# A change to a kernel

A Trainium2 kernel in Tile. Each change is traced through the code before it is run; then its result is given, and at the end why.

## The inputs

From the reference program:

~~~python
D_MODEL = 1024
BATCH = 1
SEQ = 1024
DEPTH = 2
N_MIXERS = 2
N_ATT_LAYERS = (DEPTH + 1) // N_MIXERS
N_HGRN_LAYERS = DEPTH // N_MIXERS
HEAD_DIM = 64
N_Q_HEADS = D_MODEL // HEAD_DIM
N_KV_HEADS = N_Q_HEADS // 4
GROUP = N_Q_HEADS // N_KV_HEADS
Q_DIM = N_Q_HEADS * HEAD_DIM
KV_DIM = N_KV_HEADS * HEAD_DIM
WINDOW = 128
ATT_BLOCK = 128
ROPE_DIM = HEAD_DIM // 4
ROPE_THETA = 500000.0
HGRN_EXPAND = 128
HGRN_HEADS = D_MODEL // HGRN_EXPAND
HGRN_KEY = HGRN_EXPAND
HGRN_VAL = D_MODEL // HGRN_HEADS
HGRN_KW = HGRN_HEADS * HGRN_KEY
HGRN_VW = HGRN_HEADS * HGRN_VAL
HGRN_IN_DIM = 3 * HGRN_KW + 2 * HGRN_VW
HGRN_CHUNK = 64
D_FF = -(-8 * D_MODEL // (3 * 256)) * 256
PLE_DIM = 256
ALPHA = (2 * DEPTH) ** 0.25
BETA = (8 * DEPTH) ** -0.25
LN_EPS = 1e-5
kernel_name = 'hybrid_swa_hgrn2_deepnorm_encoder'
_drawn_inputs = setup_inputs
def setup_inputs(seed: int = 0) -> dict:
    key = jax.random.key(seed)
    ks = jax.random.split(key, 17)
    f32 = jnp.float32
    D = D_MODEL
    def nrm(k, shape, scale):
        return jax.random.normal(k, shape, f32) * scale
    return {
        'x': nrm(ks[0], (BATCH, SEQ, D), 1.0),
        'p': nrm(ks[1], (DEPTH, BATCH, SEQ, PLE_DIM), 1.0),
        'att_w_qkv': nrm(ks[2], (N_ATT_LAYERS, D, Q_DIM + 2 * KV_DIM), D ** -0.5),
        'att_sink': nrm(ks[3], (N_ATT_LAYERS, N_Q_HEADS), 0.5),
        'att_w_o': nrm(ks[4], (N_ATT_LAYERS, Q_DIM, D), BETA * Q_DIM ** -0.5),
        'hgrn_w_in': nrm(ks[5], (N_HGRN_LAYERS, D, HGRN_IN_DIM), D ** -0.5),
        'hgrn_lb_logits': nrm(ks[6], (DEPTH, 2, HGRN_KW), 0.1),
        'hgrn_norm_g': 1.0 + nrm(ks[7], (N_HGRN_LAYERS, HGRN_VAL), 0.01),
        'hgrn_w_o': nrm(ks[8], (N_HGRN_LAYERS, HGRN_VW, D), BETA * HGRN_VW ** -0.5),
        'ln_mix_g': 1.0 + nrm(ks[9], (DEPTH, D), 0.01),
        'ln_mix_b': nrm(ks[10], (DEPTH, D), 0.01),
        'ffn_w_in': nrm(ks[11], (DEPTH, D, 2 * D_FF), D ** -0.5),
        'ffn_w_out': nrm(ks[12], (DEPTH, D_FF, D), BETA * D_FF ** -0.5),
        'ln_ffn_g': 1.0 + nrm(ks[13], (DEPTH, D), 0.01),
        'ln_ffn_b': nrm(ks[14], (DEPTH, D), 0.01),
        'ple_w_gate': nrm(ks[15], (DEPTH, D, D), D ** -0.5),
        'ple_w_proj': nrm(ks[16], (DEPTH, PLE_DIM, D), BETA * PLE_DIM ** -0.5),
    }
def setup_inputs(seed=0):
    import zlib
    import numpy as np
    out = dict(_drawn_inputs(seed))
    spreads = {}
    factors = {'att_sink': 8.0,
     'hgrn_lb_logits': 8.0,
     'hgrn_norm_g': 8.0,
     'ln_mix_g': 3.869,
     'ln_mix_b': 3.806,
     'ln_ffn_g': 3.998,
     'ln_ffn_b': 3.699}
    for name, (base, spread) in spreads.items():
        noise = np.random.default_rng([zlib.crc32(name.encode()), seed]).standard_normal(out[name].shape)
        drawn = base * np.exp(spread * noise) if base else spread * noise
        out[name] = jnp.asarray(drawn.astype(out[name].dtype))
    for name, factor in factors.items():
        out[name] = (out[name] * factor).astype(out[name].dtype)
    return out
~~~

## The kernel

This version passes the check below. Parts that the changes do not touch are left out, as marked.

~~~python
import math
import numpy as np
import concourse.bass as bass
from concourse import mybir
F32 = mybir.dt.float32
F32R = mybir.dt.float32r
U8 = mybir.dt.uint8
AF = mybir.ActivationFunctionType
ALU = mybir.AluOpType
PSUM = bass.MemoryType.PSUM
P = 128
S = 1024
D = 1024
KT = D // P
HALF = 512
NB = S // P
NQ, NKV, HD = 16, 4, 64
DFF = 2816
FT = DFF // P
NH = 8
ALPHA = math.sqrt(2.0)
EPS = 1e-5
FP = FT // 2
KH = KT // 2
AHEAD = 4
NA = 4
ORDER = [1, 2, 6, 7, 4, 5, 3]
def build(tc, xT, pT, wqkv, watt_o, whg, wvh, whg_o, wfi, wfo, wpg, wpp, sink, lbl, ngd, lnp,
# ... lines 29 to 31 left out
    def f32(ap):
        return ap.bitcast(F32)
    def view(tile, offset, dims):
        base = tile[:]
        return bass.AP(tensor=base.tensor, offset=offset, ap=[list(base.ap[0])] + [list(d) for d in dims])
    with (
        tc.tile_pool(name="const", bufs=1) as cp,
        tc.tile_pool(name="acts", bufs=48) as ap_,
        tc.tile_pool(name="wts", bufs=1) as wp,
        tc.tile_pool(name="tmp", bufs=1) as tp,
        tc.tile_pool(name="mmps", bufs=3, space=PSUM) as mp,
        tc.tile_pool(name="kept", bufs=1, space=bass.MemoryType.DRAM) as dp,
    ):
        idn = cp.tile([P, P], F32, name="idn")
        onef = cp.tile([P, P], F32, name="onef")
        dve.memset(onef, 1.0 / D)
        ones = cp.tile([P, P], F32R, name="ones")
        dve.tensor_copy(ones, onef)
        eps = cp.tile([P, 1], F32, name="eps")
        dve.memset(eps, EPS)
        lnt = cp.tile([P, 2, 2, 2, KT], F32, name="lnt")
        def A(name, dt=F32):
            return ap_.tile([P, HALF], dt, tag="a", name=name)
        def T(tag, name, bufs=2, dt=F32):
            return tp.tile([P, HALF], dt, tag=tag, bufs=bufs, name=name)
        def MM(name):
            return mp.tile([P, HALF], F32, tag="mm", name=name)
        def split(hi, lo, src, eng=None):
            act.copy(hi, src)
            (eng or dve).tensor_tensor(lo, src, f32(hi), op=ALU.subtract)
        def load_w(src, shape, name, eng=None):
            raw = wp.tile([P, 4 * P], F32, tag="raw", bufs=3, name=f"r_{name}")
            n = shape[0] * shape[1]
            sync.dma_start(raw[:, :n], src)
            hl = wp.tile([P, 2, 4 * P], F32R, tag="hl", bufs=5, name=f"w_{name}")
            split(hl[:, 0, :n], hl[:, 1, :n], raw[:, :n], eng)
            v = hl[:, :, :n].rearrange("p c (k m) -> p c k m", k=shape[0])
            return v[:, 0], v[:, 1]
        def chunks(nk):
            n = -(-nk // 4)
            return [(nk * i // n, nk * (i + 1) // n) for i in range(n)]
        def load_tile(w, m, nk, name, k0=0, eng=None):
            r = []
            for a, b in chunks(nk):
                e = eng[(a > 0) % len(eng)] if isinstance(eng, list) else eng
                wh, wl = load_w(w[m, :, (k0 + a) * P:(k0 + b) * P], (b - a, P), f"{name}_{m}_{a}", e)
                r += [(wh[:, i], wl[:, i]) for i in range(b - a)]
            return r
        def load_v(src, name, eng=None):
            r = []
            for a in range(0, KT, 2):
                wh, wl = load_w(src(a), (2, 2 * P), f"{name}{a}", eng)
                r += [(wh[:, i], wl[:, i]) for i in range(2)]
            return r
        def D_(tag):
            return dp.tile([P, HALF], F32, tag=tag, name=tag)
        plan, ready, at, begun = [], [], [0], [0]
        def will(key, fn, *args):
            plan.append((key, fn, args, None))
        def will2(key, begin, fn):
            plan.append((key, fn, (), begin))
        def fetch_w():
            if at[0] < len(plan):
                while begun[0] < min(at[0] + 3, len(plan)) and (begun[0] <= at[0] or plan[begun[0]][3]):
                    if plan[begun[0]][3]:
                        plan[begun[0]][3]()
                    begun[0] += 1
                key, fn, args, _ = plan[at[0]]
                ready.append((key, fn(*args)))
                at[0] += 1
        def take_w(*key, ahead=1):
            if not ready:
                fetch_w()
            k, w = ready.pop(0)
            assert k == key, (k, key)
            while len(ready) < ahead and at[0] < len(plan) and (not ready or plan[at[0]][3]):
                fetch_w()
            return w
        fx = {}
        def pair_of(raw, name, eng=None):
            hl = wp.tile([P, 2, HALF], F32R, tag="hl", bufs=5, name=name)
            split(hl[:, 0], hl[:, 1], raw, eng)
            return hl[:, 0], hl[:, 1]
        def blocks(hl):
            return [(hl[0][:, k * P:(k + 1) * P], hl[1][:, k * P:(k + 1) * P]) for k in range(4)]
        def get(src):
            raw = A("wraw")
            sync.dma_start(raw, src)
            return raw
        def sums(a, b, c, d):
            s3 = A("s3")
            pool.tensor_tensor(s3, a, c, op=ALU.subtract)
            pool.tensor_tensor(c, c, d, op=ALU.add)
            pool.tensor_tensor(a, c, a, op=ALU.subtract)
            pool.tensor_tensor(b, b, a, op=ALU.subtract)
            return s3, c, a, b
        def ffn_plan(li):
            steps = []
            def step(key, begin, fn):
                steps.append((key, begin or (lambda: None), fn))
            def w_src(f, c):
                return wfi[li][f, :, c * HALF:(c + 1) * HALF]
            def one(key, src):
                box = []
                step(key, lambda: box.append(get(src)), lambda: blocks(pair_of(box.pop(), "w1")))
            def head(f, st):
                def load():
                    st["r"] = [get(w_src(g, c)) for g in (f, FT + f) for c in range(2)]
                def first():
                    return blocks(pair_of(st["r"][0], "wp1"))
                def second():
                    r = blocks(pair_of(st["r"][1], "wp2"))
                    a11, a12, a21, a22 = st["r"]
                    st["a22"] = a22
                    st["s3"] = s3 = A("s3")
                    pool.tensor_tensor(s3, a11, a21, op=ALU.subtract)
                    tmp = A("s1")
                    pool.tensor_tensor(tmp, a21, a22, op=ALU.add)
                    st["s1"] = tmp
                    pool.tensor_tensor(a11, tmp, a11, op=ALU.subtract)
                    st["s2"] = a11
                    return r
                return load, first, second
            def mid_tail(f, st):
                def s4():
                    a12 = st["r"][1]
                    pool.tensor_tensor(a12, a12, st["s2"], op=ALU.subtract)
                    st["s4"] = a12
                    return blocks(pair_of(st["s2"], "wp6"))
                m = [(("w", f, 6), None, s4),
                     (("w", f, 5), None, lambda: blocks(pair_of(st["s1"], "wp5"))),
                     (("w", f, 7), None, lambda: blocks(pair_of(st["s3"], "wp7")))]
                t = [(("w", f, 4), None, lambda: blocks(pair_of(st["a22"], "wp4"))),
                     (("w", f, 3), None, lambda: blocks(pair_of(st["s4"], "wp3")))]
                return m, t
            for f in range(NA):
                one(("w", f, 1), w_src(f, 0))
                one(("w", f, 2), w_src(f, 1))
            tails = {}
            for f in range(FT):
                st = {}
                load, first, second = head(f, st)
                m, t = mid_tail(f, st)
                if f < NA:
                    def both(load=load, m=m, st=st):
                        load()
                        a11, a12, a21, a22 = st["r"]
                        st["a22"] = a22
                        st["s3"] = s3 = A("s3")
                        pool.tensor_tensor(s3, a11, a21, op=ALU.subtract)
                        st["s1"] = s1 = A("s1")
                        pool.tensor_tensor(s1, a21, a22, op=ALU.add)
                        pool.tensor_tensor(a11, s1, a11, op=ALU.subtract)
                        st["s2"] = a11
# ... lines 186 to 194 left out
            def out_src(p, k):
                if p == 1:
                    return wfo[li][2 * k, :, :HALF]
                if p == 2:
                    return wfo[li][2 * k + 1, :, :HALF]
                if p == 4:
                    return wfo[li][2 * k + 1, :, HALF:]
                return fx["sums"][p, k]
            for p in ORDER:
                for k in range(FP):
                    box = []
                    def begin(p=p, k=k, box=box):
                        box.append(get(out_src(p, k)))
                        box.append(get(fx["kept"][p, k]))
                    def fin(p=p, k=k, box=box):
                        w = blocks(pair_of(box[0], "wo", pool if p not in (7,) else None))
                        hl = fx["pool"].tile([P, 2, HALF], F32R, tag="x", bufs=16, name="hs")
                        split(hl[:, 0], hl[:, 1], box[1])
                        return w, (hl[:, 0], hl[:, 1])
                    step(("o", p, k), begin, fin)
            return steps
        def plan_all():
            def qkv(i):
                will(("qkv", i), load_tile, wqkv, i, KT, "qkv", 0, [dve,pool])
            def vatt():
                will(("v",), load_v, lambda a: wqkv[10 + a // 4, :, (a % 4) * 2 * P:(a % 4 + 2) * 2 * P], "v")
            for i in (8, 9):
                qkv(i)
            vatt()
            for i in range(8):
                qkv(i)
            vatt()
            for i in (8, 9, *range(8)):
                qkv(i)
            for h in range(2):
                for m in range(KT):
                    will(("ao", m), load_tile, watt_o, m, KT, "ao", 0, None if h else [dve, pool])
            def ffn(li):
                for key, begin, fn in ffn_plan(li):
                    will2(key, begin, fn)
                for h in range(2):
                    for m in range(KT):
                        will(("pp", m), load_tile, wpp[li], m, 2, "pp")
                        will(("pg", m), load_tile, wpg[li], m, KT, "pg")
            def z(i, n):
                will(("z", i, n), load_tile, whg, i * NH + n, KT, "hz", 0, pool)
            def load(n):
                if n % 2 == 0:
                    will(("hv", n // 2), load_v, lambda a: wvh[n // 2, :, a * 2 * P:(a + 2) * 2 * P], "hv", pool)
                for i in (1, 2, 0):
                    z(i, n)
            ffn(0)
            load(0)
            for n in range(NH):
                load(n)
                if n > 1:
                    z(3, n - 2)
                if n + 1 < NH:
                    load(n + 1)
                if n > 0:
                    z(3, n - 1)
                if n + 1 == NH:
                    z(3, n - 1)
            z(3, NH - 1)
            z(3, NH - 1)
            for h in range(2):
                for m in range(KT):
                    will(("ho", m), load_tile, whg_o, m, KT, "ho")
            ffn(1)
        def mm3(ps, w, x, start, stop, free=False):
            pe.matmul(ps, lhsT=w[0], rhs=x[0], start=start, stop=False, skip_group_check=free)
            pe.matmul(ps, lhsT=w[0], rhs=x[1], start=False, stop=False, skip_group_check=free)
            pe.matmul(ps, lhsT=w[1], rhs=x[0], start=False, stop=stop, skip_group_check=free)
        def chain(*gens):
            for g in gens:
                yield from g
        def lin_steps(w, xs, ps):
            for k, (wk, xk) in enumerate(zip(w, xs)):
                mm3(ps, wk, xk, k == 0, k == len(xs) - 1)
                if k % 2:
                    yield
        def lin(w, xs, name):
            ps = MM(name)
            yield from lin_steps(w, xs, ps)
            return ps
        def weave(main, side, ratio=1):
            due = 0.0
            for _ in main:
                due += ratio
                while due >= 1:
                    next(side, None)
                    due -= 1
            drain(side)
        def drain(gen):
            for _ in gen:
                pass
        def new_x(y, name):
            hi, lo = A(f"xh_{name}", F32R), A(f"xl_{name}", F32R)
            split(hi, lo, y, pool)
            return hi, lo
        def sum_in(s, y, m, yprev, eng=None):
            if m == 1:
                (eng or dve).tensor_tensor(s, yprev, y, op=ALU.add)
            elif m > 1:
                (dve if m == KT - 1 else eng or dve).tensor_tensor(s, s, y, op=ALU.add)
        def average(ps, one, src):
            hi, lo = T("t0", "avh", dt=F32R), T("t1", "avl", dt=F32R)
            split(hi, lo, src)
            pe.matmul(ps, lhsT=one, rhs=hi, start=True, stop=False)
            pe.matmul(ps, lhsT=one, rhs=lo, start=False, stop=True)
        def combine(Y, k):
            a, b, c, d = Y[k][0], Y[k][1], Y[k + KH][0], Y[k + KH][1]
            def keep(t, eng):
                hl = fx["pool"].tile([P, 2, HALF], F32R, tag="x", bufs=16, name="xc")
                split(hl[:, 0], hl[:, 1], t, eng)
                return hl[:, 0], hl[:, 1]
# ... lines 311 to 316 left out
            fx["x"][5].append(keep(t1, dve))
            fx["x"][7].append(keep(t3, dve))
            yield
            fx["x"][4].append(keep(t4, pool))
            hi, lo = A("xh22", F32R), A("xl22", F32R)
            split(hi, lo, d, dve)
            fx["x"][3].append((hi, lo))
            for m in (k, k + KH):
                for h in range(2):
                    sync.dma_start(fx["y"][m, h], Y[m][h])
            yield
        def layer_norm(ys, s, li, which, X, h, Y=None, bank=None):
            yield
            yield
            mu = (bank or MM)("mu")
            average(mu, ones, s)
            v = T("to", "v")
            for m in range(KT):
                dve.tensor_tensor(ys[m], ys[m], mu, op=ALU.subtract)
                if m == 0:
                    act.activation(v, ys[m], AF.Square)
                else:
                    sq = T("t0", "sq")
                    act.activation(sq, ys[m], AF.Square)
                    (pool if m % 2 else dve).tensor_tensor(v, v, sq, op=ALU.add)
                yield
            yield
            yield
            var = (bank or MM)("var")
            average(var, ones, v)
            rs = T("t1", "rs")
            act.activation(rs, var, AF.Sqrt, bias=eps[:, 0:1])
            for part in (rs[:, :HALF // 2], rs[:, HALF // 2:]):
                dve.reciprocal(part, part)
                yield
            mixed = which == 0 and h == 1
            for m in [m + i for m in range(KH) for i in (0, KH)] if mixed else range(KT):
                dve.tensor_tensor(ys[m], ys[m], rs, op=ALU.mult)
                act.activation(ys[m], ys[m], AF.Identity, bias=lnt[:, li, which, 1, m:m + 1],
                               scale=lnt[:, li, which, 0, m:m + 1])
                if not mixed:
                    X[m][h] = new_x(ys[m], f"{li}{which}{m}{h}")
                elif m >= KH:
                    yield from combine(Y, m - KH)
                yield
        def attention(X, Y):
            with (
                tc.tile_pool(name="qp", bufs=1) as qp,
                tc.tile_pool(name="aps", bufs=1, space=PSUM) as aps,
            ):
                am = qp.tile([P, 3 * P], F32, bufs=1, name="am")
                snk = qp.tile([P, 4, 4], F32, name="snk")
                rt = {}
                def rope_tab(h):
                    rt[h] = [T("to", f"rt{i}{h}") for i in range(2)]
                    for i in range(2):
                        sync.dma_start(rt[h][i], rope[h, :, i])
                perm = [(i + 8) % 16 if i < 16 else i for i in range(32)]
                def rotate(ps, h, hi, lo):
                    sw = T("t0", "sw")
                    dve.stream_shuffle(sw, ps, perm)
                    pool.tensor_tensor(sw, sw, rt[h][1], op=ALU.mult)
                    a = T("t1", "ra")
                    dve.tensor_tensor(a, ps, rt[h][0], op=ALU.mult)
                    dve.tensor_tensor(a, a, sw, op=ALU.add)
                    split(hi, lo, a, pool)
                Kt = [[None, None], [None, None]]
                Km = [None, None]
                V = [None] * NB
                Q = [[None, None], [None, None]]
                def xs(h):
                    return [X[k][h] for k in range(KT)]
                def k_proj(h):
                    for j in range(2):
                        ps = yield from lin(take_w("qkv", 8 + j), xs(h), "kps")
                        Kt[j][h] = (A(f"kh{j}{h}", F32R), A(f"kl{j}{h}", F32R))
                        rotate(ps, h, *Kt[j][h])
                def k_mid():
                    for j in range(2):
                        Km[j] = (A(f"kmh{j}", F32R), A(f"kml{j}", F32R))
                        for i in range(2):
                            pool.tensor_copy(Km[j][i][:, :2 * P], f32(Kt[j][0][i][:, 2 * P:]))
                            pool.tensor_copy(Km[j][i][:, 2 * P:], f32(Kt[j][1][i][:, :2 * P]))
                def q_proj(j, h):
                    Q[j][h] = (qp.tile([P, 4, HALF], F32R, tag="q", bufs=8, name=f"qh{j}{h}"),
                               qp.tile([P, 4, HALF], F32R, tag="q", bufs=8, name=f"ql{j}{h}"))
                    for t in range(4):
                        ps = yield from lin(take_w("qkv", 4 * j + t), xs(h), "qps")
                        rotate(ps, h, Q[j][h][0][:, t], Q[j][h][1][:, t])
# ... lines 406 to 423 left out
                def scores(b, j):
# ... lines 425 to 433 left out
                    mx = tp.tile([P, 2, 4], F32, tag="mx", bufs=3, name="mx")
                    early = j == 0 and b < 3
                    if early:
                        pq = [qp.tile([P, 4, HALF], F32, tag="q", bufs=8, name=f"pq{r}") for r in range(2)]
# ... lines 438 to 440 left out
                    for t in range(4):
                        yield
                        sp = [aps.tile([P, 3 * P], F32, tag="s", bufs=2, name=f"s{i}") for i in range(2)]
# ... lines 444 to 454 left out
                    ng = tp.tile([P, 2, 4], F32, tag="ng", bufs=2, name="ng")
                    dve.tensor_scalar_mul(ng, mx, -1.0)
                    es = tp.tile([P, 2, 4], F32, tag="es", bufs=2, name="es")
                    dve.tensor_tensor(es, sk, mx, op=ALU.subtract)
                    act.activation(es, es, AF.Exp)
                    den = tp.tile([P, 2, 4], F32, tag="den", bufs=2, name="den")
# ... lines 461 to 471 left out
                def values(b, j, kbs, ss):
# ... lines 473 to 476 left out
                    def add_in(r, i, kb, ph, pl):
                        vt = V[kb][:, 2 * j + r].rearrange("p c d -> p (c d)")
                        pe.matmul(op, lhsT=vt, rhs=ph, start=i == 0, stop=False)
                        pe.matmul(op, lhsT=vt, rhs=pl, start=False, stop=i == n - 1)
                        if i == n - 1:
                            d_, s_ = (slice(0, 64), slice(64, 128)) if r == 0 else (slice(64, 128), slice(0, 64))
                            act.copy(of[d_], op[s_])
                            dve.tensor_tensor(of[d_], of[d_], op[d_], op=ALU.add)
                    for r in range(2):
                        for i, kb in enumerate(kbs):
                            yield
                            tps = aps.tile([P, HALF], F32, tag="pt", bufs=2, name="tps")
# ... lines 489 to 492 left out
                            if i == 0:
                                op = aps.tile([P, HALF], F32, tag="o", bufs=1, name="o")
# ... lines 495 to 511 left out
                def both(a, b):
                    live = [a, b]
                    while live:
                        for g in list(live):
                            if next(g, 0) == 0:
                                live.remove(g)
                        yield
                seen = set()
                def groups(gs):
                    prev = None
                    for g in gs:
                        box = []
                        def first(g=g, box=box):
                            box.append((yield from scores(*g)))
                        if prev is None:
# ... lines 527 to 572 left out
        def ffn_ple(li, X, Y, pend):
            with (
                tc.tile_pool(name="hp", bufs=16) as hp,
                tc.tile_pool(name="fps", bufs=5, space=PSUM) as fps,
            ):
                fx["pool"] = hp
                fx["y"] = {(m, h): D_(f"y{m}{h}") for m in range(KT) for h in range(2)}
                fx["kept"] = {(p, k): D_(f"h{p}_{k}") for p in ORDER for k in range(FP)}
                fx["sums"] = {(p, k): D_(f"w{p}_{k}") for p in (3, 5, 6, 7) for k in range(FP)}
                xs = fx["x"] = {p: [] for p in (3, 4, 5, 6, 7)}
                xs[1] = [X[k][0] for k in range(KH)]
                xs[2] = [X[k + KH][0] for k in range(KH)]
                u1s, g0s = {}, {}
                lag = []
                def bank(name):
                    return fps.tile([P, HALF], F32, tag="f", name=name)
                def times(ps, f, p, start):
                    w = take_w("w", f, p, ahead=AHEAD)
                    for k in range(KH):
                        mm3(ps, w[k], xs[p][k], start and k == 0, k == KH - 1, True)
                        if k % 2:
                            yield
                def early(f):
                    x = bank("xa")
                    yield from times(x, f, 1, True)
                    u1 = u1s[f] = A("u1")
                    act.copy(u1, x)
                    z = bank("za")
                    yield from times(z, f, 2, True)
                    g0s[f] = g0 = A("g0")
                    dve.tensor_tensor(g0, u1, z, op=ALU.add)
                    act.activation(g0, g0, AF.Silu)
                def head(f, st):
                    x = st["x"] = bank("x")
                    yield from times(x, f, 1, True)
                    u1 = T("t0", "u1")
                    act.copy(u1, x)
                    z = MM("z")
                    yield from times(z, f, 2, True)
                    g0 = st["g0"] = A("g0")
                    dve.tensor_tensor(g0, u1, z, op=ALU.add)
# ... lines 614 to 618 left out
                    def out(t):
                        if u1 is None:
                            act.copy(t, x)
                        else:
                            dve.tensor_tensor(t, u1, x, op=ALU.add)
# ... lines 624 to 630 left out
                def tail(f, st):
                    x, z, u2, u3 = (st[n] for n in ("x", "z", "u2", "u3"))
                    yield from times(x, f, 4, False)
                    if f in u1s:
                        up = T("to", "up")
                        dve.tensor_tensor(up, u1s[f], x, op=ALU.add)
                        h0 = g0s[f]
                        dve.tensor_tensor(h0, h0, up, op=ALU.mult)
                    else:
                        h0 = st["g0"]
                        act.activation(h0, h0, AF.Silu)
                        dve.tensor_tensor(h0, h0, x, op=ALU.mult)
                    yield from times(z, f, 3, False)
                    h1 = A("h1")
                    dve.tensor_tensor(h1, u2, z, op=ALU.add)
                    act.activation(h1, h1, AF.Silu)
                    dve.tensor_tensor(h1, h1, u3, op=ALU.mult)
                    st["h"] = h0, h1
                def spill(k, sa, sb):
                    (a, b), (c, d) = sa["h"], sb["h"]
                    t3, t2, t4 = A("th3"), A("th2"), A("th4")
                    pool.tensor_tensor(t3, d, b, op=ALU.subtract)
                    pool.tensor_tensor(b, b, a, op=ALU.subtract)
                    pool.tensor_tensor(t2, d, b, op=ALU.subtract)
                    pool.tensor_tensor(t4, c, t2, op=ALU.subtract)
                    lag.append([(fx["kept"][p, k], t) for p, t in zip(ORDER, (a, c, t2, t3, t4, b, d))])
                def w_sums(k):
                    e, o = wfo[li][2 * k], wfo[li][2 * k + 1]
                    a, b, c, d = get(e[:, :HALF]), get(o[:, :HALF]), get(e[:, HALF:]), get(o[:, HALF:])
                    s3, s1, s2, s4 = sums(a, b, c, d)
                    lag.append([(fx["sums"][p, k], t) for p, t in ((7, s3), (5, s1), (6, s2), (3, s4))])
                def store(n=0):
                    while len(lag) > n:
                        for dst, src in lag.pop(0):
                            sync.dma_start(dst, src)
                def matmuls_in():
                    sts = {}
                    for f in range(FT):
                        st = sts[f] = {}
                        if f >= NA:
                            yield from head(f, st)
                        if f:
                            yield from tail(f - 1, sts[f - 1])
                        store()
                        yield from mid(f, st)
                        if f % 2 == 0 and f:
                            spill(f // 2 - 1, sts.pop(f - 2), sts.pop(f - 1))
                        elif f % 2:
                            w_sums(f // 2)
                    yield from tail(FT - 1, sts[FT - 1])
                    store()
                    spill(FP - 1, sts[FT - 2], sts[FT - 1])
                    store()
                def matmuls_out():
                    s = {}
                    for m in range(KT):
                        for h in range(2):
                            Y[m][h] = A(f"y{m}{h}")
                    for m0, h in ((0, 0), (0, 1), (KH, 1), (KH, 0)):
                        for m in range(m0, m0 + KH):
                            sync.dma_start(Y[m][h], fx["y"][m, h])
                    xb, zb = [], []
                    def done(p, i):
# ... lines 694 to 720 left out
                    def sum_up(h, m):
                        n = order[h].index(m)
                        if n == 0:
                            s[h] = T("to", f"s{h}")
                        sum_in(s[h], Y[m][h], n, Y[order[h][0]][h], pool)
                    for p in ORDER:
                        if p == 1:
                            xb[:] = [bank("ox") for _ in range(4)]
                        elif p in (2, 5):
                            zb[:] = [bank("oz"), *(MM("oz") for _ in range(3))]
                        into = xb if p in (1, 6, 7, 4) else zb
                        for k in range(FP):
                            w, hh = take_w("o", p, k, ahead=AHEAD - 1)
                            for i in range(4):
                                mm3(into[i], w[i], hh, p in (1, 2, 5) and k == 0, k == FP - 1, True)
                                if k == FP - 1:
                                    done(p, i)
                            yield
                            yield
                        if p == 4:
                            xb.clear()
                            norms[0] = layer_norm([Y[m][0] for m in range(KT)], s[0], li, 1, X, 0, None, bank)
                            yield "half"
                    norms[1] = layer_norm([Y[m][1] for m in range(KT)], s[1], li, 1, X, 1, None, bank)
                def ple(h):
                    pv = []
                    for k in range(2):
                        raw = T("t1", "praw")
                        sync.dma_start(raw, pT[li, k * P:(k + 1) * P, h * HALF:(h + 1) * HALF])
                        hl = hp.tile([P, 2, HALF], F32R, tag="x", name=f"p{k}{h}")
                        split(hl[:, 0], hl[:, 1], raw)
                        pv.append((hl[:, 0], hl[:, 1]))
                    xs = [X[k][h] for k in range(KT)]
                    for m in range(KT):
                        wpr = take_w("pp", m)
                        pr = fps.tile([P, HALF], F32, tag="f", name="pr")
                        for k in range(2):
                            mm3(pr, wpr[k], pv[k], k == 0, k == 1)
                        yield
                        ps = yield from lin(take_w("pg", m), xs, "pgps")
                        sg = T("t0", "psg")
                        end = li == 1 and m == KT - 1
                        w = HALF // 2 if end else HALF
                        for a in range(0, HALF, w):
                            c = slice(a, a + w)
                            act.activation(sg[:, c], ps[:, c], AF.Sigmoid)
                            dve.tensor_tensor(sg[:, c], sg[:, c], pr[:, c], op=ALU.mult)
                            (dve if end else pool).tensor_tensor(Y[m][h][:, c], Y[m][h][:, c], sg[:, c], op=ALU.add)
                            if li == 1:
                                sync.dma_start(outT[m * P:(m + 1) * P, h * HALF + a:h * HALF + a + w], Y[m][h][:, c])
                def renew(h):
                    for m in range(KT):
                        X[m][h] = new_x(Y[m][h], f"n{m}{h}")
                        yield
                norms = {}
                def all_early():
                    for f in range(NA):
                        yield from early(f)
                weave(all_early(), pend, 2)
                drain(matmuls_in())
                out = matmuls_out()
                while next(out) != "half":
                    pass
                weave(out, norms[0], 0.9)
                weave(ple(0), norms[1], 0.7)
                if li == 1:
                    drain(ple(1))
                    return None
                weave(ple(1), renew(0), 1)
                return renew(1)
        def hgrn(X, Y, pend):
            O = [[None, None] for _ in range(NH)]
            with (
                tc.tile_pool(name="gp", bufs=2) as gp,
                tc.tile_pool(name="gps", bufs=1, space=PSUM) as gps,
            ):
                hm = gp.tile([P, 8, P], U8, bufs=1, name="hm")
# ... lines 798 to 801 left out
                ng = gp.tile([P, 1], F32, bufs=1, name="ng")
                sync.dma_start(ng, ngd)
                onev = gp.tile([P, P], F32R, bufs=1, name="onev")
                dve.tensor_scalar_mul(onev, onef, float(D))
                lg = gp.tile([P, 2, 2, NH], F32, bufs=1, name="lg")
                sync.dma_start(lg, lbl)
                lm = gp.tile([P, 2, NH], F32, bufs=1, name="lm")
# ... lines 809 to 816 left out
                lb = gp.tile([P, 2, NH], F32, bufs=1, name="lb")
                dve.tensor_tensor(lb, lg[:, 0], lg[:, 1], op=ALU.add)
                dve.tensor_tensor(lb, lb, lg[:, 0], op=ALU.subtract)
                lbm = gp.tile([P, 2, NH], F32, bufs=1, name="lbm")
                dve.tensor_scalar_sub(lbm, lb, 1.0)
                om = gp.tile([P, 2, NH], F32, bufs=1, name="om")
                dve.tensor_scalar(om, lb, -1.0, 1.0, ALU.mult, ALU.add)
                st = {}
                V = {}
                def G(tag, name, bufs, shape=(2, HALF)):
                    return gp.tile([P, *shape], F32, tag=tag, bufs=bufs, name=name)
                def aux(name):
                    return gps.tile([P, HALF], F32, tag="aux", bufs=3, name=name)
                def v_proj(pr, h):
                    w = take_w("hv", pr)
                    vt = V[pr, h] = G("v", f"v{pr}{h}", 3, (4, 2 * P))
# ... lines 833 to 844 left out
                def z(i, n, h):
                    xs = [X[k][h] for k in range(KT)]
                    ps = yield from lin(take_w("z", i, n), xs, "zps")
                    sg = T("t0", "sg")
                    act.activation(sg, ps, AF.Sigmoid)
                    return ps, sg
                def gate(n, h):
                    ps, sg = yield from z(3, n, h)
                    dve.tensor_tensor(sg, sg, ps, op=ALU.mult)
                    dve.scalar_tensor_tensor(O[n][h], O[n][h], ng[:, 0:1], sg, ALU.mult, ALU.mult)
# ... lines 855 to 868 left out
                def levels(n, h):
# ... lines 870 to 872 left out
                    lv = gps.tile([P, 4, P], F32, tag="lv", bufs=2, name="lv0")
# ... lines 874 to 879 left out
                    for l in range(7):
                        B = 1 << l
                        lv = gps.tile([P, 4, P], F32, tag="lv", bufs=2, name=f"lv{l + 1}")
# ... lines 883 to 904 left out
                        if l == 6:
                            dst = t["t128"] = gp.tile([P, 2, 4], F32, tag="t128", bufs=3, name=f"tt{n}{h}")
# ... lines 907 to 912 left out
                def states(n, h):
# ... lines 914 to 917 left out
                    U = []
                    for d in range(2):
# ... lines 920 to 929 left out
                        if d == 0:
                            for c in range(4):
                                if c < 3:
                                    dst = Ss[:, 0, c + 1]
                                elif h == 0:
                                    S1 = t["Snext"] = gp.tile([P, P], F32, tag="Sn", bufs=2, name="Sn")
# ... lines 936 to 985 left out
                def load(n, h):
                    if n % 2 == 0:
                        yield from v_proj(n // 2, h)
                    yield from proj(n, h)
                def work(n, h):
                    if h == 0 and n > 0:
                        yield from out(n - 1, 0)
                    yield from levels(n, h)
                    yield from states(n, h)
                    if h == 1 and n + 1 < NH:
                        yield from out(n, 1)
                weave(load(0, 0), pend, 0.75)
                for n in range(NH):
                    def main0():
                        yield from load(n, 1)
                        if n > 1:
                            yield from gate(n - 2, 0)
                    def main1():
                        if n + 1 < NH:
                            yield from load(n + 1, 0)
                        if n > 0:
                            yield from gate(n - 1, 1)
                        if n + 1 == NH:
                            yield from gate(n - 1, 0)
# ... lines 1010 to 1014 left out
                def split_o(n, h):
                    tag = slots[h][n]
                    if tag:
                        hl = gp.tile([P, 2, HALF], F32R, tag=tag, bufs=count[tag], name=f"oh{n}{h}")
                        hi, lo = hl[:, 0], hl[:, 1]
                    else:
                        hi, lo = A(f"ohh{n}{h}", F32R), A(f"ohl{n}{h}", F32R)
                    split(hi, lo, O[n][h])
                    oh[h].append((hi, lo))
                def splits(h, a, b):
                    for n in range(a, b):
                        split_o(n, h)
                        yield
                norms = {}
                def out_proj(h):
                    s = T("to", "s")
                    ys = []
                    for m in range(KT):
                        ps = yield from lin(take_w("ho", m), oh[h], "hops")
                        y = Y[m][h] = A(f"hy{m}{h}")
                        dve.scalar_tensor_tensor(y, f32(X[m][h][0]), ALPHA, ps, ALU.mult, ALU.add)
                        dve.scalar_tensor_tensor(y, f32(X[m][h][1]), ALPHA, y, ALU.mult, ALU.add)
                        sum_in(s, y, m, ys[-1] if ys else None, pool)
                        ys.append(y)
                    norms[h] = layer_norm(ys, s, 1, 0, X, h, Y)
# ... lines 1040 to 1045 left out
        X = [[None, None] for _ in range(KT)]
        Y = [[None, None] for _ in range(KT)]
        def fetch_x(h, k):
            raw = A("xraw")
            sync.dma_start(raw, xT[k * P:(k + 1) * P, h * HALF:(h + 1) * HALF])
            return raw
        def split_x(h, k, raw):
            X[k][h] = A(f"x0h{k}{h}", F32R), A(f"x0l{k}{h}", F32R)
            split(*X[k][h], raw)
        pend = attention(X, Y)
        pend = ffn_ple(0, X, Y, pend)
        pend = hgrn(X, Y, pend)
        ffn_ple(1, X, Y, pend)
def _tiles(w):
    k, m = w.shape
    return w.reshape(k // P, P, m // P, P).transpose(2, 1, 0, 3).reshape(m // P, P, k)
def _head_order():
    return [h for j in range(2) for t in range(4) for h in (8 * j + t, 8 * j + 4 + t)]
# ... lines 1064 to 1078 left out
        pT=inp["p"][:, 0].transpose(0, 2, 1),
# ... lines 1080 to 1086 left out
        wpg=np.stack([_tiles(w) for w in inp["ple_w_gate"]]),
        wpp=np.stack([_tiles(w) for w in inp["ple_w_proj"]]),
# ... lines 1089 to 1113 left out
def kernel(**inputs):
# ... lines 1115 to 1119 left out
    for name, a in _layout({k: np.asarray(v) for k, v in inputs.items()}).items():
        arrays[f"in_{name}_dram"] = a
        args.append(nc.dram_tensor(f"in_{name}_dram", a.shape, mybir.dt.from_np(a.dtype), kind="ExternalInput").ap())
    args.append(nc.dram_tensor("out_0_dram", (D, S), F32, kind="ExternalOutput").ap())
# ... lines 1124 to 1128 left out
~~~

## The check

Each version is built for the chip and then run in the instruction-level simulator with its race detector on. The run must end, and the outputs must be finite and agree with the reference within bounds. A version can fail by a data race, a semaphore race, a deadlock, NaN or inf, wrong values, a read of memory that it has not written, or a refusal by the build. The simulator fills memory that was never written with NaN and refuses most reads of bytes that still belong to an earlier tile. Tile gives a tile its slot at its first write; tiles of one tag take their slots in the order in which the code first writes them, while other ready work may be reordered; a deadlock over slots is found when the kernel is built.

## Change 1, to the kernel above

~~~diff
--- before.py
+++ after.py
@@ -167,6 +167,18 @@
             for f in range(NA):
                 one(("w", f, 1), w_src(f, 0))
                 one(("w", f, 2), w_src(f, 1))
+                if f == 1:
+                    for m in range(KT):
+                        box = []
+                        def begin(m=m, box=box):
+                            raw = wp.tile([P, 4 * P], F32, tag="raw", bufs=3, name="r_pp")
+                            sync.dma_start(raw[:, :2 * P], wpp[li][m])
+                            box.append(raw)
+                        def fin(box=box):
+                            hl = wp.tile([P, 2, HALF], F32R, tag="hl", bufs=5, name="w_pp")
+                            split(hl[:, 0, :2 * P], hl[:, 1, :2 * P], box[0][:, :2 * P])
+                            return [tuple(hl[:, i, k * P:(k + 1) * P] for i in range(2)) for k in range(2)]
+                        step(("pp", m), begin, fin)
             tails = {}
             for f in range(FT):
                 st = {}
@@ -207,10 +219,12 @@
                         box.append(get(out_src(p, k)))
                         box.append(get(fx["kept"][p, k]))
                     def fin(p=p, k=k, box=box):
-                        w = blocks(pair_of(box[0], "wo", pool if p not in (7,) else None))
-                        hl = fx["pool"].tile([P, 2, HALF], F32R, tag="x", bufs=16, name="hs")
-                        split(hl[:, 0], hl[:, 1], box[1])
-                        return w, (hl[:, 0], hl[:, 1])
+                        r = []
+                        for raw, eng, name in ((box[0], pool, "wo"), (box[1], dve, "hs")):
+                            hl = fx["pool"].tile([P, 2, HALF], F32R, tag="x", bufs=16, name=name)
+                            split(hl[:, 0], hl[:, 1], raw, eng)
+                            r.append((hl[:, 0], hl[:, 1]))
+                        return blocks(r[0]), r[1]
                     step(("o", p, k), begin, fin)
             return steps
         def plan_all():
@@ -234,8 +248,19 @@
                     will2(key, begin, fn)
                 for h in range(2):
                     for m in range(KT):
-                        will(("pp", m), load_tile, wpp[li], m, 2, "pp")
-                        will(("pg", m), load_tile, wpg[li], m, KT, "pg")
+                        box = []
+                        def begin(m=m, box=box):
+                            raw = fx["pool"].tile([P, 2, HALF], F32, tag="x", bufs=16, name="r_pg")
+                            sync.dma_start(raw.rearrange("p c n -> p (c n)"), wpg[li][m])
+                            box.append(raw)
+                        def fin(box=box):
+                            r = []
+                            for c in range(2):
+                                hl = fx["pool"].tile([P, 2, HALF], F32R, tag="x", bufs=16, name="w_pg")
+                                split(hl[:, 0], hl[:, 1], box[0][:, c])
+                                r += blocks((hl[:, 0], hl[:, 1]))
+                            return r
+                        will2(("pg", m), begin, fin)
             def z(i, n):
                 will(("z", i, n), load_tile, whg, i * NH + n, KT, "hz", 0, pool)
             def load(n):
@@ -323,17 +348,23 @@
             fx["x"][3].append((hi, lo))
             for m in (k, k + KH):
                 for h in range(2):
-                    sync.dma_start(fx["y"][m, h], Y[m][h])
+                    act.dma_start(fx["y"][m, h], Y[m][h])
             yield
         def layer_norm(ys, s, li, which, X, h, Y=None, bank=None):
             yield
             yield
             mu = (bank or MM)("mu")
             average(mu, ones, s)
-            v = T("to", "v")
+            mixed = which == 0 and h == 1
+            v = None if mixed else T("to", "v")
+            var = (bank or MM)("var") if mixed else None
             for m in range(KT):
                 dve.tensor_tensor(ys[m], ys[m], mu, op=ALU.subtract)
-                if m == 0:
+                if mixed:
+                    sq = T("t0", "sq")
+                    act.activation(sq, ys[m], AF.Square)
+                    pe.matmul(var, lhsT=onef, rhs=sq, start=m == 0, stop=m == KT - 1)
+                elif m == 0:
                     act.activation(v, ys[m], AF.Square)
                 else:
                     sq = T("t0", "sq")
@@ -342,14 +373,14 @@
                 yield
             yield
             yield
-            var = (bank or MM)("var")
-            average(var, ones, v)
+            if not mixed:
+                var = (bank or MM)("var")
+                average(var, ones, v)
             rs = T("t1", "rs")
             act.activation(rs, var, AF.Sqrt, bias=eps[:, 0:1])
             for part in (rs[:, :HALF // 2], rs[:, HALF // 2:]):
                 dve.reciprocal(part, part)
                 yield
-            mixed = which == 0 and h == 1
             for m in [m + i for m in range(KH) for i in (0, KH)] if mixed else range(KT):
                 dve.tensor_tensor(ys[m], ys[m], rs, op=ALU.mult)
                 act.activation(ys[m], ys[m], AF.Identity, bias=lnt[:, li, which, 1, m:m + 1],
@@ -578,6 +609,7 @@
                 fx["pool"] = hp
                 fx["y"] = {(m, h): D_(f"y{m}{h}") for m in range(KT) for h in range(2)}
                 fx["kept"] = {(p, k): D_(f"h{p}_{k}") for p in ORDER for k in range(FP)}
+                fx["pr"] = {(m, h): D_(f"pr{m}{h}") for m in range(KT) for h in range(2)}
                 fx["sums"] = {(p, k): D_(f"w{p}_{k}") for p in (3, 5, 6, 7) for k in range(FP)}
                 xs = fx["x"] = {p: [] for p in (3, 4, 5, 6, 7)}
                 xs[1] = [X[k][0] for k in range(KH)]
@@ -646,14 +678,15 @@
                     act.activation(h1, h1, AF.Silu)
                     dve.tensor_tensor(h1, h1, u3, op=ALU.mult)
                     st["h"] = h0, h1
-                def spill(k, sa, sb):
+                def spill(k, sa, sb, rest=False):
                     (a, b), (c, d) = sa["h"], sb["h"]
                     t3, t2, t4 = A("th3"), A("th2"), A("th4")
                     pool.tensor_tensor(t3, d, b, op=ALU.subtract)
                     pool.tensor_tensor(b, b, a, op=ALU.subtract)
                     pool.tensor_tensor(t2, d, b, op=ALU.subtract)
                     pool.tensor_tensor(t4, c, t2, op=ALU.subtract)
-                    lag.append([(fx["kept"][p, k], t) for p, t in zip(ORDER, (a, c, t2, t3, t4, b, d))])
+                    ts = list(zip(ORDER, (a, c, t2, t3, t4, b, d)))
+                    lag.append([(fx["kept"][p, k], t) for p, t in (ts[2:] if rest else ts)])
                 def w_sums(k):
                     e, o = wfo[li][2 * k], wfo[li][2 * k + 1]
                     a, b, c, d = get(e[:, :HALF]), get(o[:, :HALF]), get(e[:, HALF:]), get(o[:, HALF:])
@@ -662,7 +695,7 @@
                 def store(n=0):
                     while len(lag) > n:
                         for dst, src in lag.pop(0):
-                            sync.dma_start(dst, src)
+                            act.dma_start(dst, src)
                 def matmuls_in():
                     sts = {}
                     for f in range(FT):
@@ -677,10 +710,12 @@
                             spill(f // 2 - 1, sts.pop(f - 2), sts.pop(f - 1))
                         elif f % 2:
                             w_sums(f // 2)
+                    store()
+                    act.dma_start(fx["kept"][1, FP - 1], sts[FT - 2]["h"][0])
                     yield from tail(FT - 1, sts[FT - 1])
-                    store()
-                    spill(FP - 1, sts[FT - 2], sts[FT - 1])
-                    store()
+                    act.dma_start(fx["kept"][2, FP - 1], sts[FT - 1]["h"][0])
+                    late.append(lambda: spill(FP - 1, sts[FT - 2], sts[FT - 1], True))
+                late = []
                 def matmuls_out():
                     s = {}
                     for m in range(KT):
@@ -730,7 +765,11 @@
                             zb[:] = [bank("oz"), *(MM("oz") for _ in range(3))]
                         into = xb if p in (1, 6, 7, 4) else zb
                         for k in range(FP):
-                            w, hh = take_w("o", p, k, ahead=AHEAD - 1)
+                            if p == 1 and k == 1:
+                                late.pop()()
+                            if p == 1 and k == 4:
+                                store()
+                            w, hh = take_w("o", p, k, ahead=6)
                             for i in range(4):
                                 mm3(into[i], w[i], hh, p in (1, 2, 5) and k == 0, k == FP - 1, True)
                                 if k == FP - 1:
@@ -742,22 +781,32 @@
                             norms[0] = layer_norm([Y[m][0] for m in range(KT)], s[0], li, 1, X, 0, None, bank)
                             yield "half"
                     norms[1] = layer_norm([Y[m][1] for m in range(KT)], s[1], li, 1, X, 1, None, bank)
+                def shares():
+                    pv = {}
+                    for h in range(2):
+                        for k in range(2):
+                            raw = A("praw")
+                            sync.dma_start(raw, pT[li, k * P:(k + 1) * P, h * HALF:(h + 1) * HALF])
+                            hl = hp.tile([P, 2, HALF], F32R, tag="x", bufs=16, name=f"p{k}{h}")
+                            split(hl[:, 0], hl[:, 1], raw)
+                            pv[k, h] = hl[:, 0], hl[:, 1]
+                    yield
+                    for m in range(KT):
+                        w = take_w("pp", m, ahead=3)
+                        for h in range(2):
+                            ps = bank("pr")
+                            for k in range(2):
+                                mm3(ps, w[k], pv[k, h], k == 0, k == 1)
+                            yield
+                            t = A("prs")
+                            act.copy(t, ps)
+                            act.dma_start(fx["pr"][m, h], t)
                 def ple(h):
-                    pv = []
-                    for k in range(2):
-                        raw = T("t1", "praw")
-                        sync.dma_start(raw, pT[li, k * P:(k + 1) * P, h * HALF:(h + 1) * HALF])
-                        hl = hp.tile([P, 2, HALF], F32R, tag="x", name=f"p{k}{h}")
-                        split(hl[:, 0], hl[:, 1], raw)
-                        pv.append((hl[:, 0], hl[:, 1]))
                     xs = [X[k][h] for k in range(KT)]
                     for m in range(KT):
-                        wpr = take_w("pp", m)
-                        pr = fps.tile([P, HALF], F32, tag="f", name="pr")
-                        for k in range(2):
-                            mm3(pr, wpr[k], pv[k], k == 0, k == 1)
-                        yield
-                        ps = yield from lin(take_w("pg", m), xs, "pgps")
+                        pr = T("t1", "pr")
+                        sync.dma_start(pr, fx["pr"][m, h])
+                        ps = yield from lin(take_w("pg", m, ahead=2), xs, "pgps")
                         sg = T("t0", "psg")
                         end = li == 1 and m == KT - 1
                         w = HALF // 2 if end else HALF
@@ -775,8 +824,10 @@
                 norms = {}
                 def all_early():
                     for f in range(NA):
+                        if f == 2:
+                            yield from shares()
                         yield from early(f)
-                weave(all_early(), pend, 2)
+                weave(all_early(), pend, 1)
                 drain(matmuls_in())
                 out = matmuls_out()
                 while next(out) != "half":
~~~

### Trace

1. Hunks in order.
 - `ffn_plan`: eight ("pp", m) steps after f == 1, using `wp` tags "raw" (3) and "hl" (5).
 - "o" `fin`: both splits now go to `hp` tag "x" (16).
 - `ffn(li)`: "pp" leaves the tail; "pg" gets a begin/fin in tag "x", one raw and two pairs.
 - `combine`: stores move to `act`.
 - `layer_norm`: in the mixed case `var` accumulates over eight F32 matmuls in one "mm" bank, without `v`.
 - `fx["pr"]`: 16 DRAM tiles.
 - `spill(rest)`, `store` on `act`, `late`.
 - "o" takes use ahead=6.
 - `shares` fills `fx["pr"]`; `ple` reads it into "t1".
 - The weave ratio goes from 2 to 1.

2. Plan keys against takes. Planned: (0,1),(0,2),(1,1),(1,2), pp 0..7, (2,1),(2,2),(3,1),(3,2). Taken: early(0), early(1), then `if f == 2: yield from shares()` takes pp 0..7, then early(2) and early(3). The tail plans pg 0..7 twice; `ple(0)` and `ple(1)` take eight each and no longer take pp. The assert in `take_w` holds. Each `box` is new per m and bound as a default, and `li` is the enclosing function's argument.

3. wp slots. `begun[0] < at[0] + 3` gives at most three raws begun, one of which its split frees: three slots suffice. After a take with ahead 4 there are four ready "hl" tiles and one current, which is 5 of 5; pp with ahead 3 needs no more. The pp pair writes columns :256 only, and the returned blocks k = 0, 1 cover exactly those.

4. Shapes. "pg" raw [P,2,512] is viewed as [P,1024], the width `load_tile` read for KT chunks. Blocks come out as c*4+k, which is k order. `rearrange` is called on the tile itself; `f32(hi)` likewise calls an AP method on bare tiles, so that form is plausible. F32 and F32R tiles in "x" have equal bytes.

5. Tag "x" early. Can pv and the kept xc tiles exhaust 16? `combine` fills x[4..7], four per k, so 16, plus four pv. Main yields: 8 for f = 0, 1, one in `shares`, 16 inside its loop, 8 for f = 2, 3: 33. The side spends 2+8+2+2 = 14 steps before its normalise loop, and each k costs at least one yield for m < KH, two printed in combine and one after. Shares' last pv matmuls are traced at main step 25, when the side has done about 24 steps: at most two or three combines, so up to 12 xc plus four pv, 16. The fourth combine comes after pv's last reader. Prefix steps in `pend` would only delay the side. That closes.

6. Tag "x" when "o" begins. Take (21,7) leaves (21,4), (21,3), o0, o1 ready, needing four slots. The xc tiles of p = 6 and 5 (eight) had their last matmuls earlier. Later takes add two slots each, and p = 7 and p = 4 free theirs. Steady state at ahead 6: 7 * 2 = 14.

7. The "o" to "pg" boundary. At the last "o" take, current o holds 2, five ready pg hold 10, and begun raws are 3: 15. The sixth pg's first pair makes 16 and its second needs a 17th. Does that close a cycle? The slot can come from the current o pair, whose matmuls into `zb` depend only on tiles already written; they come later in the code but can be scheduled while the split waits. They take no "x" tile, so the wait ends. `ple` then starts with five ready pgs and ahead=2 fetches no more until they shrink.

8. Fetching past the plan segment. After the last pg the next entry ("hv",0) has no begin, so it is fetched only once `ready` is empty: four "hl" tiles of 5. The pg begins use `fx["pool"]`, which is the current `hp`, since they are only reached from "o" takes.

9. Kept data. ORDER maps a→1, c→2. `act.dma_start(fx["kept"][1, FP - 1], sts[FT - 2]["h"][0])` writes a and the next writes c = sts[21]["h"][0] after its tail. `ts[2:]` covers p = 6,7,4,5,3. `late` runs at p=1,k=1 and `store()` at k=4. By then plan lookahead reaches index about 4+6+3 = 13; kept[6,10] is index 32. kept[1,10] and kept[2,10], indices 10 and 21, are written before matmuls_out. The prefetch at the end of matmuls_in reads kept[1,0..5], stored long before. Spill changes b, not a or c, so the early stores carry the right values. w_sums(10) is stored before the last tail. No read precedes its write, and the act/sync pair on one DRAM tile is a tracked dependency.

10. Variance. `onef` holds 1/D, the same factor as `ones`; the sum over m of 1/D times squared centred values equals the old average. F32 operands are legal: TensorE takes fp32, and output is fp32, 512 columns, one bank. The Trainium skill's PSUM page says a second first_mm in the same bank and quadrant clears an open group's bits; `var` has its own "mm" bank (mu, var: two of three), and `early`/`shares` use `fps` banks, so nothing clears it. Banks total 3 + 5 = 8, unchanged. Only m == 0 starts and m == 7 stops; `sq` cycles two "t0" slots.

11. `ple` with norms[1] on "t1" (2). rs keeps one slot; pr(m) uses the other and frees after the multiply by `pr`. avl frees after its matmul. pr(m+1) waits only for pr(m), whose reader needs no "t1". Each `fx["pr"][m, h]` is written by `act.dma_start` in `shares`, long before. The DRAM tags "pr{m}{h}" clash with none. GpSimd sees SBUF only in `Y += sg`.

12. "a" slots (48). Y 16 + X both halves 32 = 48 at the end, and the new pg raws and pr avoid "a". Early: X half 0 16, Y 16, u1/g0 4, praw 4, raws and prs a few, about 42 to 44; each combine frees four Y for two x[3]. At take (3,2): 16 + x[3] 8 + u1/g0 7 + leftovers of the first `both` 2 + second `both` 6 = 39, with all four combines already traced, leaving nine. Lines 186 to 194 and 311 to 316 are left out, so this is an estimate, tight but not over. In matmuls_out: Y 16, a..d 4, t 3, raws 6 and a few: well below.

13. Weighing. No data, bank or value fault appears. The riskiest new access is tag "x" at the o/pg boundary, closed by the last o matmuls freeing their pair without needing a slot. The remaining doubt is slots in "a" under the slower weave, where hidden lines matter. The forecast is that the check passes.

Verdict before the run: it passes the check (chance of passing: 77 in 100).

### Result

The version passed the check. It also gave the right result on a Trainium2 chip.

## Why change 1 passed

A near version produced NaN or inf:

~~~text
NonfiniteError: h1_10_4390 has 65536 nan elements, 100%
~~~

From that version to this one:

~~~diff
--- before.py
+++ after.py
@@ -679,5 +679,5 @@
                     dve.tensor_tensor(h1, h1, u3, op=ALU.mult)
                     st["h"] = h0, h1
-                def spill(k, sa, sb):
+                def spill(k, sa, sb, rest=False):
                     (a, b), (c, d) = sa["h"], sb["h"]
                     t3, t2, t4 = A("th3"), A("th2"), A("th4")
@@ -686,5 +686,6 @@
                     pool.tensor_tensor(t2, d, b, op=ALU.subtract)
                     pool.tensor_tensor(t4, c, t2, op=ALU.subtract)
-                    lag.append([(fx["kept"][p, k], t) for p, t in zip(ORDER, (a, c, t2, t3, t4, b, d))])
+                    ts = list(zip(ORDER, (a, c, t2, t3, t4, b, d)))
+                    lag.append([(fx["kept"][p, k], t) for p, t in (ts[2:] if rest else ts)])
                 def w_sums(k):
                     e, o = wfo[li][2 * k], wfo[li][2 * k + 1]
@@ -710,7 +711,9 @@
                         elif f % 2:
                             w_sums(f // 2)
+                    store()
+                    act.dma_start(fx["kept"][1, FP - 1], sts[FT - 2]["h"][0])
                     yield from tail(FT - 1, sts[FT - 1])
-                    store()
-                    late.append(lambda: spill(FP - 1, sts[FT - 2], sts[FT - 1]))
+                    act.dma_start(fx["kept"][2, FP - 1], sts[FT - 1]["h"][0])
+                    late.append(lambda: spill(FP - 1, sts[FT - 2], sts[FT - 1], True))
                 late = []
                 def matmuls_out():
~~~

The easiest place to break was the last kept tile of p = 1. The spill of the last f-pair now runs late, at `p == 1 and k == 1`, and its stores go out at `k == 4`, while "o" takes prefetch with `ahead=6`.

After take k, six entries are ready, so `at` is k + 7. The last fetch saw `at` = k + 6, and `begun[0] < min(at[0] + 3, ...)` let it begin up to index k + 8. `get(fx["kept"][1, 10])`, index 10, is therefore issued at take k = 2, ahead of the `store()` at k = 4.

`act.dma_start(fx["kept"][1, FP - 1], sts[FT - 2]["h"][0])` writes that tile in `matmuls_in`, before any such read. The near version lacked it: its late spill stored all seven tiles. The message names `h1_10`, which is `D_(f"h{p}_{k}")` for p = 1, k = 10, with 128 × 512 = 65536 elements, all NaN, as in never-written memory.

The tile of p = 2 is index 21, begun at index 13 and so after k = 4. The five left to `ts[2:]` start at p = 6, whose last is index 32. The rule, that a read must follow its write in code order, comes from code and check.

The trace in hindsight. The forecast was right. Step 9 decided it: it saw a and c stored before `matmuls_out`, though it never drew that `kept[1,10]` is begun at take k = 2.

- Step 9 is false in "4+6+3 = 13": before the store the last take is k = 3, so index 11 is the furthest begun.
- Step 7 is false in "`ple` then starts with five ready pgs": `ahead=6` leaves six, and five remain after the first pop.
- Step 6 is false in "Later takes add two slots each" for the first "o" take: going from `AHEAD` of 4 to `ahead=6` it fetches three entries, six slots. The total of 14 holds.
- Step 8 is false in "only reached from "o" takes": the "o" takes begin the pg entries up to the eighth, and the pg takes in `ple` begin the other eight. The same `hp` is still open there, so its conclusion holds.

The pass settles, for this build, the slot doubts at the o/pg boundary (step 7) and in tag "a" (step 12). Step 12 was an estimate resting on left-out lines. Step 5 also relied on partly hidden `combine` and `pend` code.

To carry over. When a store is moved later in a kernel whose loads are prefetched, compute the furthest entry begun at each take from the ready depth and the begin window, and check that every tile in that range is stored earlier in the code.
